# A change to a kernel

A Trainium2 kernel in raw Bass. Each change is traced through the code before it is run; then its result is given, and at the end why.

## The inputs

From the reference program:

~~~python
D_MODEL = 1024
BATCH = 1
SEQ = 256
DEPTH = 2
DEC_BATCH = 8
DEC_SEQ = 4
PAST_LEN = 2048
PAGE_SIZE = 128
SSD_HEAD_DIM = 64
SSD_INNER = D_MODEL
SSD_HEADS = SSD_INNER // SSD_HEAD_DIM
SSD_GROUPS = 2
SSD_HPG = SSD_HEADS // SSD_GROUPS
SSD_STATE = 128
SSD_CONV = 4
SSD_CHUNK = 128
SSD_CONV_DIM = SSD_INNER + 2 * SSD_GROUPS * SSD_STATE
SSD_IN = SSD_INNER + SSD_CONV_DIM + SSD_HEADS
RWKV_HEAD_DIM = 64
RWKV_DIM = D_MODEL
RWKV_HEADS = RWKV_DIM // RWKV_HEAD_DIM
RWKV_DECAY_LORA = 64
RWKV_A_LORA = 64
RWKV_GATE_LORA = 128
RWKV_IN = 3 * RWKV_DIM + RWKV_DECAY_LORA + RWKV_A_LORA + RWKV_GATE_LORA
RWKV_LN_EPS = 64e-5
MLA_HEADS = 8
MLA_NOPE = 128
MLA_ROPE = 64
MLA_QK = MLA_NOPE + MLA_ROPE
MLA_V = 128
MLA_Q_RANK = 512
MLA_KV_RANK = 256
MLA_IN = MLA_Q_RANK + MLA_KV_RANK + MLA_ROPE
MLA_OUT = MLA_HEADS * MLA_V
ROPE_BASE = 10000.0
Q_BLOCK = 128
IN_DIM = SSD_IN + RWKV_IN + MLA_IN
N_BRANCH = 3
D_FF = 2816
FFN_CONV = 3
NORM_EPS = 1e-6
~~~

The reference program's inputs, by name, type and shape:

~~~text
x_prompt: float32 [1, 256, 1024]
x_sample: float32 [8, 4, 1024]
cache_kv_latent: float32 [2, 160, 128, 256]
cache_k_rope: float32 [2, 160, 128, 64]
page_table: int32 [8, 16]
state_ssm: float32 [2, 8, 16, 64, 128]
state_ssm_conv: float32 [2, 8, 3, 1536]
state_rwkv: float32 [2, 8, 16, 64, 64]
state_rwkv_shift: float32 [2, 8, 3328]
state_ffn_conv: float32 [2, 8, 2, 5632]
norm_mix_g: float32 [2, 1024]
w_in: float32 [2, 1024, 6736]
ssd_conv_w: float32 [2, 4, 1536]
ssd_conv_b: float32 [2, 1536]
ssd_dt_bias: float32 [2, 16]
ssd_a_log: float32 [2, 16]
ssd_d: float32 [2, 16]
ssd_norm_g: float32 [2, 1024]
rwkv_shift_mu: float32 [2, 3328]
rwkv_w0: float32 [2, 1024]
rwkv_w_up: float32 [2, 64, 1024]
rwkv_a0: float32 [2, 1024]
rwkv_a_up: float32 [2, 64, 1024]
rwkv_g_up: float32 [2, 128, 1024]
rwkv_k_k: float32 [2, 1024]
rwkv_k_a: float32 [2, 1024]
rwkv_r_k: float32 [2, 16, 64]
rwkv_ln_g: float32 [2, 1024]
rwkv_ln_b: float32 [2, 1024]
mla_q_a_g: float32 [2, 512]
mla_w_q_b: float32 [2, 512, 8, 192]
mla_kv_a_g: float32 [2, 256]
mla_w_kb: float32 [2, 256, 8, 128]
mla_w_vb: float32 [2, 256, 8, 128]
mla_q_norm_g: float32 [2, 192]
mla_k_norm_g: float32 [2, 192]
w_gate: float32 [2, 1024, 3072]
b_gate: float32 [2, 3072]
w_o_ssd: float32 [2, 1024, 1024]
w_o_rwkv: float32 [2, 1024, 1024]
w_o_mla: float32 [2, 1024, 1024]
w_out: float32 [2, 1024, 1024]
norm_ffn_g: float32 [2, 1024]
ffn_w_up: float32 [2, 1024, 5632]
ffn_conv_w: float32 [2, 3, 5632]
ffn_conv_b: float32 [2, 5632]
ffn_w_down: float32 [2, 2816, 1024]
~~~

## The kernel

This version passes the check below. Parts that the changes do not touch are left out, as marked.

~~~python
from contextlib import ExitStack
import numpy as np
import concourse.bass as bass
from concourse import mybir
F32 = mybir.dt.float32
I32 = mybir.dt.int32
F32R = mybir.dt.float32r
ALU = mybir.AluOpType
ACT = mybir.ActivationFunctionType
AX = mybir.AxisListType
ds = bass.ds
P = 128
# ... lines 13 to 16 left out
NB = 8
NS = 4
NSAM = NB * NS
T = SEQ + NSAM
TOK = [(0, 128), (128, 128), (SEQ, NSAM)]
PAGES = 16
NPOOL = 160
# ... lines 24 to 29 left out
HEADS, NOPE, ROPE, QRANK, KVRANK = 8, 128, 64, 512, 256
# ... lines 31 to 120 left out
    def __init__(self, eng, sem, base=0):
        self.eng, self.sem, self.base, self.n = eng, sem, base, 0
# ... lines 123 to 126 left out
class Kit:
# ... lines 128 to 135 left out
    def ldram(self, name):
        a = self.d[name]
        names = "abcdefg"[:len(a.shape) - 1]
        s = a[ds(self.layer, 1)]
        sp = " ".join(names)
        first = f"(l {names[0]})" if names else "l"
        return s.rearrange(f"l {sp} -> {first} {' '.join(names[1:])}")
class Stage:
# ... lines 144 to 150 left out
        self.sems = []
        return self
    def sem(self, name):
        s = self.nc.alloc_semaphore(name + self.tag)
        self.sems.append(s)
        return s
    def sb(self, name, shape, dt=F32):
        return self.ctx.enter_context(self.nc.sbuf_tensor(name + self.tag, shape, dt))
    def ps(self, name, shape, dt=F32):
        return self.ctx.enter_context(self.nc.psum_tensor(name + self.tag, shape, dt))
# ... lines 161 to 176 left out
def bc(ap, n):
    return ap.unsqueeze(len(ap.shape)).to_broadcast(list(ap.shape) + [n])
def load_x(nc, k):
    with Stage(nc) as st:
        x_tm = st.sb("x_tm", [P, 3, D])
        banks = st.ps("x_banks", [P, 8, BANK])
        loaded, transposed, copied = st.sem("x_loaded"), st.sem("x_transposed"), st.sem("x_copied")
        with st.block() as block:
            @block.sync
            def _(sp):
                sp.dma_start(k.const[:, :], k.d["const"]).then_inc(loaded, 16)
                sp.dma_start(x_tm[:, 0:2, :], k.d["x_prompt"].rearrange("o (n p) d -> p (o n) d", p=P)).then_inc(loaded, 16)
                sp.dma_start(x_tm[0:NSAM, 2, :], k.d["x_sample"].rearrange("b t d -> (b t) d")).then_inc(loaded, 16)
            @block.tensor
            def _(pe):
                pe.wait_ge(loaded, 48)
                for d in range(DT):
                    for n, (first, rows) in enumerate(TOK):
                        last = nc.tensor.transpose(banks[:, d, first:first + rows],
                                                   x_tm[0:rows, n, d * P:(d + 1) * P], k.col("ident", 0, rows, rows))
                    last.then_inc(transposed, 1)
            @block.vector
            def _(dve):
                for d in range(DT):
                    dve.wait_ge(transposed, d + 1)
                    nc.vector.tensor_copy(k.xT[:, d, :], banks[:, d, 0:T]).then_inc(copied, 1)
# ... lines 203 to 208 left out
def round_unit(nc, act, ring, heads, loaded, multiplied, rounded, turn, slot, first, per=16, tiles=DT * 2):
# ... lines 210 to 213 left out
def rest_unit(ops, eng, ring, heads, rests, rounded, split, turn, slot, tiles=DT * 2):
# ... lines 215 to 218 left out
    nc.tensor.matmul(out, wh, xh, start=start, stop=False)
    nc.tensor.matmul(out, wh, xl, start=False, stop=False)
    return nc.tensor.matmul(out, wl, xh, start=False, stop=stop)
# ... lines 222 to 225 left out
def mla_project(nc, k):
    w = k.ldram("w_in")
    with Stage(nc) as st:
# ... lines 229 to 243 left out
        banks = st.ps("mla_banks", [P, 8, BANK])
        loaded = [st.sem(f"weights_loaded{i}") for i in range(4)]
# ... lines 246 to 254 left out
            def _(sp):
                for q in range(4):
                    sp.dma_start(ring[:, 0, 2 * q:2 * q + 2, :],
                                 w[2 * q * P:2 * (q + 1) * P, OFF_MLA:OFF_MLA + 256].rearrange("(t p) n -> p t n", p=P)).then_inc(piece_in[q], 16)
                for i in range(1, 3):
                    sp.dma_start(ring[:, i, :, :], w[:, OFF_MLA + 256 * i:OFF_MLA + 256 * (i + 1)].rearrange("(t p) n -> p t n", p=P)).then_inc(loaded[i], 16)
                sp.wait_ge(y_summed, 2)
                for j in range(2):
                    sp.dma_start(ring[:, 3, :, j * ROPE:(j + 1) * ROPE], w[:, OFF_MLA + 768:OFF_MLA + 832].rearrange("(t p) n -> p t n", p=P)).then_inc(loaded[3], 16)
                for buf, name in ((k.w_kb, "mla_w_kb"), (k.w_vb, "mla_w_vb")):
                    sp.dma_start(buf[:, :, :], k.ldram(name).rearrange("(t p) h e -> p t (h e)", p=P)).then_inc(kv_in, 16)
                sp.wait_ge(kv_in, 32)
                sp.wait_ge(lat_kept, 2)
                sp.dma_start(k.ldram("p_kv_latent").rearrange("o (n p) r -> p (o n) r", p=P), lat_tm[:, 0:2, :]).then_inc(stored, 16)
                sp.dma_start(k.ldram("s_kv_latent").rearrange("b t r -> (b t) r"), lat_tm[0:NSAM, 2, :]).then_inc(stored, 16)
                sp.wait_ge(rotated, 3)
                sp.dma_start(k.ldram("p_k_rope").rearrange("o (n p) r -> p (o n) r", p=P), k.kpe_tm[:, 0:2, :]).then_inc(stored, 16)
                sp.dma_start(k.ldram("s_k_rope").rearrange("b t r -> (b t) r"), k.kpe_tm[0:NSAM, 2, :]).then_inc(stored, 16)
                sp.wait_ge(stored, 64)
# ... lines 274 to 427 left out
def mla_qkv(nc, k):
    with Stage(nc) as st:
# ... lines 430 to 435 left out
        ss = st.sb("qk_sumsq", [P, 2, HEADS])
        banks = st.ps("qkv_banks", [P, 8, BANK])
        loaded, made, step = st.sem("weights_loaded"), st.sem("rows_made"), st.sem("dve_step")
# ... lines 439 to 447 left out
            def _(sp):
                sp.dma_start(w_q[:, :, :], k.ldram("mla_w_q_b").rearrange("(t p) h e -> p t (h e)", p=P)).then_inc(loaded, 16)
# ... lines 450 to 569 left out
def mla_prompt(nc, k):
    with Stage(nc) as st:
        s = st.sb("scores", [P, 2, 384])
# ... lines 573 to 575 left out
        banks = st.ps("attn_banks", [P, 8, BANK])
# ... lines 577 to 582 left out
        with st.block() as block:
            @block.sync
            def _(sp):
                sp.wait_ge(row_kept, 12)
                sp.dma_start(k.d["scratch_vec"].rearrange("t n d -> t n d"), rows[:, :, :]).then_inc(rows_out, 16)
                sp.wait_ge(rows_out, 16)
# ... lines 589 to 635 left out
            def _(act):
                def exps(h):
                    b = h % 2
                    act.wait_ge(peaked, h + 1)
                    for qt, (a, z) in enumerate(spans):
                        last = nc.scalar.activation(s[:, b, a:z], s[:, b, a:z], ACT.Exp, bias=top[:, b, qt:qt + 1], accum_out=den[:, b, qt:qt + 1])
                    last.then_inc(exped, 1)
                def keep_turned(h):
                    act.wait_ge(turned, h + 1)
                    if h >= 2:
                        act.wait_ge(out, h - 1)
                    nc.scalar.copy(pT[:, h % 2, :], banks[:, 2 + h % 2, 0:384]).then_inc(t_kept, 1)
                def keep_out(h):
                    act.wait_ge(out, h + 1)
                    nc.scalar.copy(k.o_mla[:, h, 0:SEQ], banks[:, 4 + h % 2, 0:SEQ]).then_inc(o_kept, 1)
                for h in range(HEADS + 2):
                    if h < HEADS:
                        exps(h)
                    if 1 <= h <= HEADS:
                        keep_turned(h - 1)
                    if h >= 2:
                        keep_out(h - 2)
            @block.vector
            def _(dve):
# ... lines 660 to 681 left out
                for h in range(HEADS + 1):
                    if h < HEADS:
                        peaks(h)
                    if h >= 1:
                        norm(h - 1)
                    if h < HEADS:
# ... lines 688 to 693 stand in the diff
        sq = st.sb("new_key_sq", [NSAM, HEADS * NOPE])
        sqp = st.sb("new_rope_sq", [NSAM, ROPE])
        ss, ssp = st.sb("new_key_sumsq", [NSAM, HEADS]), st.sb("new_rope_sumsq", [NSAM, 1])
        mask = st.sb("new_mask", [NSAM, NSAM])
        banks = st.ps("absorb_banks", [P, 8, BANK])
# ... lines 699 to 709 stand in the diff
                    for half in range(2):
                        for i in range(4):
                            last = nc.tensor.transpose(banks[:, 2 * r + half, i * P:(i + 1) * P],
                                                       k.w_kb[:, r, (4 * half + i) * P:(4 * half + i + 1) * P], k.col("ident"))
                        last.then_inc(turned, 1)
                for j in range(2):
                    for t in range(2):
                        last = nc.tensor.matmul(banks[0:NSAM, 5 + j, :], k.ckvT[:, t, SEQ:T], k.w_kb[:, t, j * 512:(j + 1) * 512],
# ... lines 718 to 729 left out
                nc.tensor.matmul(banks[0:NSAM, 7, 0:256], k.kpe_rT[:, SEQ:T], k.qr[0:ROPE, 0, :, :].rearrange("p b c -> p (b c)"),
                                 start=False, stop=True).then_inc(new_made, 1)
            @block.scalar
            def _(act):
                for r in range(2):
                    for half in range(2):
                        act.wait_ge(turned, 2 * r + half + 1)
                        nc.scalar.copy(kbT[:, 4 * half:4 * half + 4, r * P:(r + 1) * P],
                                       banks[:, 2 * r + half, :].rearrange("p (i n) -> p i n", n=P)).then_inc(t_kept, 1)
# ... lines 739 to 748 stand in the diff
                nc.vector.memset(k.new_c[NSAM:2 * NSAM, :], 0.0)
                nc.vector.memset(k.new_c[2 * NSAM:P, :], 0.0)
                nc.vector.memset(k.new_scores[:, :, :], -1e30)
                c(nc.vector.tensor_scalar(mask[:, :], k.col("segtri", rows=NSAM), -1.0, 1e30, ALU.add, ALU.mult))
# ... lines 753 to 756 left out
                for half in range(2):
                    rows = slice(ROPE * half, ROPE * half + ROPE)
# ... lines 759 to 761 left out
                nc.vector.memset(k.qr[ROPE:P, 0, :, :], 0.0)
                nc.vector.memset(k.qr[0:ROPE, 1, :, :], 0.0)
                dve.wait_ge(squared, 2)
                c(nc.vector.tensor_reduce(ss[:, :], sq[:, :].rearrange("p (h e) -> p h e", e=NOPE), AX.X, ALU.add))
# ... lines 766 to 780 stand in the diff
    full = [P, VQ, 64]
    def over_v(n, t):
        return k.vec[:, n, t:t + 1, :].to_broadcast(full)
# ... lines 784 to 804 left out
def cache_attention(nc, k):
    J = PAGES + 1
    LAST = NB - 1
    KW = HEADS * NOPE
    WQ = KW + 64
    KB = (KW + 32) // 3
    LW = KVRANK + 1
# ... lines 812 to 814 left out
    TOTAL, LN, EXP, SCALE, TOP, TURN_TOP, SPREAD, SOFT = 0, 1, 2, 3, 4, 6, 7, 8
    VALUES = {10: (0, 8), 12: (8, J)}
# ... lines 817 to 826 stand in the diff
        free = k.w_kb[:, :, :].rearrange("p a b -> p (a b)")
        def reuse(first, *shape):
# ... lines 829 to 833 left out
        ss = reuse(1088, 2, PAGES, HEADS)
# ... lines 835 to 837 left out
        kpe_sq = k.samT[:, 0:2, :, :].rearrange("p a b c -> p (a b c)").rearrange("p (j c) -> p j c", c=ROPE)
        sq = st.sb("key_sq", [P, 2, KW + 32])
        ssp = st.sb("rope_sumsq", [P, PAGES])
        peak = st.sb("query_max", [32, 1])
        acc = k.qa
# ... lines 843 to 851 stand in the diff
        scaled, topped, top_turned, peaked, spread, shifted, exped = (st.sem(n) for n in (
            "scores_scaled", "page_max_ready", "max_turned", "max_diag_ready", "max_spread", "scores_shifted", "exp_ready"))
# ... lines 854 to 866 left out
        def query_cols(slot):
            return slice(0, 32) if slot == 0 else slice(32 + KW, WQ)
# ... lines 869 to 871 left out
            return (3 * x, 0) if slot == 0 else (3 * x + 2, KB - 32)
        with st.block() as block:
# ... lines 874 to 887 stand in the diff
                                     k.d["scratch_vec"][NS * b:NS * b + NS, n, :].rearrange("t (h d) -> h t d", d=64)).then_inc(rows_back, 16)
                sp.dma_start(k.state[:, :, :], k.ldram("state_rwkv").rearrange("b h v k -> (b h) v k")).then_inc(rows_back, 16)
                with sp.Fori(1, NB // 2) as i:
                    for slot in range(2):
                        for g in range(4):
                            sp.wait_ge(outed, i * (2 * GROUPS) + ((slot - 2) * GROUPS + g // 2 + 1))
                            load(i * 2 + slot, slot, g)
                sp.wait_ge(pool_step, POOL_STEPS)
                sp.dma_start(k.ldram("s_rwkv").rearrange("b h v k -> (b h) v k"), k.state[:, :, :]).then_inc(rwkv_out, 16)
                sp.wait_ge(rwkv_out, 16)
            @block.gpsimd
            def _(pool):
                pool.wait_ge(rows_back, 16 * (6 * NB + 1))
                assert rwkv_sample_pool(nc, k, pool, pool_step) == POOL_STEPS
            @block.tensor
            def _(pe):
                def turn(b, slot, uses, j):
                    if j % 4 == 0:
                        pe.wait_ge(in_l[slot][j // 4], uses * 128 + 128)
                    if not (is_first(b) and j == 0):
                        pe.wait_ge(t_kept, b * PAGES + j)
# ... lines 909 to 915 left out
                def body(b, slot, uses):
                    base = b * PAGES
                    pe.wait_ge(q_split, b + 1)
# ... lines 919 to 940 left out
                def finish(b, slot, at):
# ... lines 942 to 948 left out
                    if at in VALUES:
                        if at == min(VALUES):
                            pe.wait_ge(exped, b + 1)
                        for j in range(*VALUES[at]):
                            g = j % 4
                            c = lat[:, slot, j, :] if j < PAGES else new_c1[:, :]
                            last = nc.tensor.matmul(mbank[32 * g:32 * g + 32, 0:LW], s[:, slot, j, :], c, start=j < 4, stop=j + 4 >= J,
                                                    skip_group_check=True)
                        last.then_inc(outed, 1)
                    if at == FOLD:
                        pe.wait_ge(sums_kept, b + 1)
                        for r in range(2):
                            nc.tensor.matmul(mbank[:, 320 + r * 32:320 + (r + 1) * 32], sums[:, r * P:(r + 1) * P], fold[:, :],
                                             start=True, stop=True, skip_group_check=True)
# ... lines 963 to 969 stand in the diff
                for h in range(HEADS):
                    for r in range(2):
                        last = nc.tensor.matmul(mbank[:, h * 32:(h + 1) * 32], k.w_vb[:, r, h * P:(h + 1) * P],
                                                acc[:, r, :, h * NS:(h + 1) * NS], start=r == 0, stop=r == 1, skip_group_check=True)
# ... lines 974 to 985 stand in the diff
                    if not (is_first(b) and j < 2):
                        act.wait_ge(scored, b * PAGES + (j - 1))
# ... lines 988 to 991 left out
                def body(b, slot, uses):
                    base = b * PAGES
                    for j in range(PAGES):
# ... lines 995 to 1005 left out
                        if j in ROPE_AT:
                            half = ROPE_AT.index(j)
                            for g in range(2 * half, 2 * half + 2):
                                act.wait_ge(in_l[slot][g], uses * 128 + 128)
                            if not (is_first(b) and half == 0):
                                act.wait_ge(rope_sum, b * 2 + half)
                            nc.scalar.activation(kpe_sq[:, :, :], kpe[:, slot, 8 * half:8 * half + 8, :], ACT.Square).then_inc(rope_sq, 1)
                        if not is_first(b):
                            finish(b - 1, 1 - slot, j)
                def finish(b, slot, at):
                    if at == LN:
                        act.wait_ge(tot, b + 1)
                        nc.scalar.activation(ss[:, slot, :, :], ss[:, slot, :, :], ACT.Ln, bias=k.col("eps"), scale=1.0 / QK).then_inc(inverse, 1)
                    if at == EXP:
                        act.wait_ge(inverse, b * 2 + 1)
                        nc.scalar.activation(ss[:, slot, :, :], ss[:, slot, :, :], ACT.Exp, scale=-0.5).then_inc(inverse, 1)
                    if at == NEW:
                        nc.scalar.copy(s[:, slot, PAGES, :], k.new_scores[:, ds(b, 1), :].rearrange("p o c -> p (o c)")).then_inc(new_kept, 1)
# ... lines 1024 to 1032 left out
            @block.vector
            def _(dve):
                nc.vector.memset(lat[:, :, :, KVRANK:LW], 1.0).then_inc(ready, 1)
# ... lines 1036 to 1043 stand in the diff
                    nc.vector.tensor_tensor(wl[:, :, cols], k.qa[:, :, ds(b, 1), :].rearrange("p r o c -> p r (o c)"),
# ... lines 1045 to 1051 stand in the diff
                    nc.vector.tensor_tensor(cl[:, x, :], xbank[:, 0:2 * P], ch[:, x, :].bitcast(F32), ALU.subtract).then_inc(t_kept, 1)
                def body(b, slot, uses):
                    base = b * PAGES
                    for j in range(PAGES):
                        x = j % 2
                        if j + 2 < PAGES:
# ... lines 1058 to 1064 left out
                        nc.vector.tensor_reduce(ss[:, slot, j, :], sq[:, x, f:f + KW].rearrange("p (h e) -> p h e", e=NOPE), AX.X, ALU.add).then_inc(summed, 1)
# ... lines 1066 to 1073 left out
                def finish(b, slot, at):
                    if at == TOTAL:
                        dve.wait_ge(summed, b * PAGES + PAGES)
                        dve.wait_ge(rope_sum, b * 2 + 2)
                        nc.vector.tensor_tensor(ss[:, slot, :, :], ss[:, slot, :, :], bc(ssp[:, :], HEADS), ALU.add).then_inc(tot, 1)
                    if at == SCALE:
                        dve.wait_ge(inverse, b * 2 + 2)
                        dve.wait_ge(taken, b * PAGES + PAGES)
                        sv = s[:, slot, 0:PAGES, :].rearrange("p j (h t) -> p (j h) t", t=NS)
                        nc.vector.tensor_tensor(sv, sv, bc(ss[:, slot, :, :].rearrange("p j h -> p (j h)"), NS), ALU.mult).then_inc(scaled, 1)
# ... lines 1084 to 1090 left out
                    if at == SPREAD:
                        dve.wait_ge(spread, b + 1)
                        nc.vector.tensor_tensor(s[:, slot, :, :], s[:, slot, :, :], mbank[:, 288:320].unsqueeze(1).to_broadcast([P, J, 32]), ALU.subtract).then_inc(shifted, 1)
                    if at == KEEP:
                        dve.wait_ge(outed, b * GROUPS + GROUPS)
                        nc.vector.tensor_copy(sums[:, :], mbank[:, 0:LW]).then_inc(sums_kept, 1)
                    if at == DIVIDE:
# ... lines 1098 to 1100 left out
                        nc.vector.tensor_tensor(acc[:, :, ds(b, 1), :].rearrange("p r o c -> p r (o c)"), mbank[:, 320:384].rearrange("p (r c) -> p r c", r=2),
                                                inv[:, :].unsqueeze(1).to_broadcast([P, 2, 32]), ALU.mult).then_inc(divided, 1)
# ... lines 1103 to 1107 left out
def ssd_project(nc, k):
# ... lines 1109 to 1113 left out
    with Stage(nc) as st:
        ring = st.sb("w_ring", [P, RING, DT * G * P])
        heads, rests = st.sb("w_heads", [P, RING, DT * G * P], F32R), st.sb("w_rests", [P, RING, DT * G * P], F32R)
# ... lines 1117 to 1125 left out
        banks = st.ps("ssd_banks", [P, 8, BANK])
        loaded = [st.sem(f"weights_loaded{r}") for r in range(RING)]
        piece_in = [st.sem(f"first_piece_loaded{q}") for q in range(3)]
        piece_rounded, piece_split = st.sem("first_pieces_rounded"), st.sem("first_pieces_split")
        rounded, split = st.sem("weights_rounded"), st.sem("weights_split")
# ... lines 1131 to 1138 left out
        with st.block() as block:
            @block.sync
            def _(sp):
                for q in range(4):
                    sp.dma_start(piece(ring, q).rearrange("p (t n) -> p t n", n=G * P),
                                 w[2 * q * P:2 * (q + 1) * P, ORDER[0] * G * P:(ORDER[0] + 1) * G * P].rearrange("(t p) n -> p t n", p=P)).then_inc(piece_in[q] if q < 3 else loaded[0], 16)
                for u in range(1, NU + 1):
                    if u >= RING:
                        sp.wait_ge(split, u - RING + 1)
                    sp.dma_start(ring[:, u % RING, :].rearrange("p (t n) -> p t n", n=G * P),
                                 w[:, ORDER[u] * G * P:(ORDER[u] + 1) * G * P].rearrange("(t p) n -> p t n", p=P)).then_inc(loaded[u % RING], 16)
                    if u == RING - 1:
                        sp.wait_ge(normed, 1)
                        for b in range(NB):
                            sp.dma_start(k.d["scratch_y"][NS * b:NS * b + NS, :].rearrange("t (h d) -> h t d", d=64),
                                         k.vec_y[16 * b:16 * b + 16, :, :]).then_inc(y_out, 16)
                    if u == RING:
                        sp.wait_ge(y_out, 16 * NB)
                        sp.dma_start(sam_rows[:, :], k.d["scratch_y"]).then_inc(y_back, 16)
                sp.wait_ge(rows_kept, 3)
                sp.dma_start(k.ldram("p_ssm_conv").rearrange("o j c -> (o j) c"), rows[0:3, :]).then_inc(stored, 16)
                sp.dma_start(k.ldram("s_ssm_conv").rearrange("b j c -> (b j) c"), rows[3:3 + 3 * NB, :]).then_inc(stored, 16)
                sp.wait_ge(stored, 32)
# ... lines 1162 to 1296 left out
def merge(nc, k):
# ... lines 1298 to 1300 left out
    with Stage(nc) as st:
        ring = st.sb("w_ring", [P, RING, 2 * DT * P])
        heads, rests = st.sb("w_heads", [P, RING, 2 * DT * P], F32R), st.sb("w_rests", [P, RING, 2 * DT * P], F32R)
# ... lines 1304 to 1306 left out
        banks = st.ps("merge_banks", [P, 8, BANK])
        loaded = [st.sem(f"weights_loaded{r}") for r in range(RING)]
# ... lines 1309 to 1318 left out
            def _(sp):
                for u in range(NU):
                    r = u % RING
                    if u >= RING:
                        sp.wait_ge(split, u - RING + 1)
                    for g in range(2):
                        if u < N:
                            br, d = u // DT, u % DT
                            src = wg[:, gate_tile(u) * P:(gate_tile(u) + 1) * P] if g == 0 else k.ldram(branches[br][0])[:, d * P:(d + 1) * P]
                        else:
                            d = 2 * (u - N) + g
                            src = k.ldram("w_out")[:, d * P:(d + 1) * P]
                        sp.dma_start(ring[:, r, g * DT * P:(g + 1) * DT * P].rearrange("p (t n) -> p t n", n=P),
                                     src.rearrange("(t p) n -> p t n", p=P)).then_inc(loaded[r], 16)
# ... lines 1333 to 1435 left out
def ffn(nc, k):
# ... lines 1437 to 1439 left out
    with Stage(nc) as st:
        ring = st.sb("w_ring", [P, RING, 2 * DT * P])
        heads, rests = st.sb("w_heads", [P, RING, 2 * DT * P], F32R), st.sb("w_rests", [P, RING, 2 * DT * P], F32R)
# ... lines 1443 to 1451 left out
        banks = st.ps("ffn_banks", [P, 8, BANK])
        loaded = [st.sem(f"weights_loaded{r}") for r in range(RING)]
# ... lines 1454 to 1470 left out
            def _(sp):
                def unit(i, r, first):
                    if not first:
                        sp.wait_ge(split, (i - 1) * RING + r + 1)
                    for g in range(2):
                        sp.dma_start(ring[:, r, g * DT * P:(g + 1) * DT * P].rearrange("p (t n) -> p t n", n=P),
                                     wu[:, ds((i * RING + r) * P + g * D_FF, P)].rearrange("(t p) n -> p t n", p=P)).then_inc(loaded[r], 16)
                rounds(sp, FT, RING, unit)
                for u in range(FT, FT + ND):
                    r, (d, half) = u % RING, down(u)
                    sp.wait_ge(split, u - RING + 1)
                    for q, (t0, t1) in enumerate(((0, 6), (6, HT))):
                        sp.dma_start(ring[:, r, t0 * P:t1 * P].rearrange("p (t n) -> p t n", n=P),
                                     k.ldram("ffn_w_down")[(half * HT + t0) * P:(half * HT + t1) * P, d * P:(d + 1) * P].rearrange(
                                         "(t p) n -> p t n", p=P)).then_inc(loaded[r], 16)
# ... lines 1486 to 1649 left out
        banks = st.ps("x_banks", [P, 6, BANK])
# ... lines 1651 to 1653 left out
            def _(pe):
                for n, (first, rows) in enumerate(TOK):
                    for d in range(DT):
                        last = nc.tensor.transpose(banks[0:rows, 2 * n + d // 4, d % 4 * P:(d % 4 + 1) * P], k.xT[:, d, first:first + rows], k.col("ident"))
                    last.then_inc(turned, 1)
            @block.vector
            def _(dve):
                for n, (first, rows) in enumerate(TOK):
                    dve.wait_ge(turned, n + 1)
                    nc.vector.tensor_copy(x_tm[0:rows, n, :], banks[0:rows, 2 * n:2 * n + 2, :].rearrange("p a n -> p (a n)")).then_inc(kept, 1)
            @block.sync
            def _(sp):
                sp.wait_ge(kept, 3)
                sp.dma_start(k.d["y_prompt"].rearrange("o (n p) d -> p (o n) d", p=P), x_tm[:, 0:2, :]).then_inc(stored, 16)
                sp.dma_start(k.d["y_sample"].rearrange("b t d -> (b t) d"), x_tm[0:NSAM, 2, :]).then_inc(stored, 16)
                sp.wait_ge(stored, 32)
# ... lines 1670 to 1675 left out
        last = nc.tensor.matmul(total, k.col("ones"), sq[:, d, :], start=d == 0, stop=d == DT - 1, skip_group_check=True)
# ... lines 1677 to 1690 left out
def norm_rests(nc, dve, sq, heads, rests, headed, rested):
    for d in range(DT):
        dve.wait_ge(headed, d + 1)
        nc.vector.tensor_tensor(rests[:, d, :], sq[:, d, :], heads[:, d, :].bitcast(F32), ALU.subtract).then_inc(rested, 1)
def rwkv_enter(nc, k):
# ... lines 1696 to 1698 left out
    C = 0.6065306597126334
    r_f, k_f, v_f = k.fT[:, 0:8, :], k.fT[:, 8:16, :], k.fT[:, 16:24, :]
    w = k.ldram("w_in")
# ... lines 1702 to 1708 stand in the diff
    TURN_KK = {11: 0, 13: 1, 17: 2, 21: 3}
    GROW = {12: 0, 14: 1, 18: 2, 22: 3}
    RK = {13: 0, 15: 1, 20: 2, 23: 3}
# ... lines 1712 to 1716 left out
    with Stage(nc) as st:
        ring = st.sb("w_ring", [P, RING, DT * P])
        heads, rests = st.sb("w_heads", [P, RING, DT * P], F32R), st.sb("w_rests", [P, RING, DT * P], F32R)
        lora = st.sb("lora_weights_then_last_rows", [P, RWKV_IN])
        wa_up, g_up, last_rows = lora[:, 0:D], lora[:, D:2 * D], lora[0:1 + NB, :]
        E = st.sb("kk_then_growth", [P, DT, T])
# ... lines 1723 to 1734 left out
        banks = st.ps("u_banks", [P, 8, BANK])
        total, turn_shift = banks[:, 6, 0:T], banks[:, 6, T:T + RT * NB]
        loaded = [st.sem(f"weights_loaded{r}") for r in range(RING)]
        rounded, split = st.sem("weights_rounded"), st.sem("weights_split")
# ... lines 1739 to 1750 left out
        cum_ready, before, to_end, e_before, e_end, samples_kept = (st.sem(n) for n in (
            "decay_sums_ready", "sum_before_ready", "sum_to_end_ready", "exp_before", "exp_to_end", "kk_samples_kept"))
# ... lines 1753 to 1778 left out
        with st.block() as block:
            @block.sync
            def _(sp):
                def unit(s):
# ... lines 1783 to 1785 left out
                    sp.dma_start(ring[:, s % RING, :].rearrange("p (t n) -> p t n", n=P),
                                 w[:, at:at + P].rearrange("(t p) n -> p t n", p=P)).then_inc(loaded[s % RING], 16)
# ... lines 1788 to 1790 left out
                sp.dma_start(shift_rows, k.ldram("state_rwkv_shift")).then_inc(shift_in, 16)
                unit(2)
                sp.dma_start(wa_up[0:64, :], k.ldram("rwkv_w_up")).then_inc(up_in, 16)
                sp.dma_start(wa_up[64:128, :], k.ldram("rwkv_a_up")).then_inc(up_in, 16)
                sp.dma_start(sconv_rows, k.ldram("state_ssm_conv").rearrange("b j c -> (b j) c")).then_inc(states_in, 16)
                sp.dma_start(fconv_rows, k.ldram("state_ffn_conv").rearrange("b j c -> (b j) c")).then_inc(states_in, 16)
                for t in range(1, 4):
                    load_rows(sp, t, params_in)
                sp.dma_start(g_up, k.ldram("rwkv_g_up")).then_inc(up_in, 16)
# ... lines 1800 to 1802 left out
                sp.dma_start(k.ldram("p_rwkv_shift"), last_rows[0:1, :]).then_inc(stored, 16)
                sp.dma_start(k.ldram("s_rwkv_shift"), last_rows[1:1 + NB, :]).then_inc(stored, 16)
# ... lines 1805 to 1905 left out
            def _(act):
                def round_weights(s):
                    r = s % RING
                    act.wait_ge(loaded[r], s // RING * 16 + 16)
# ... lines 1910 to 1933 left out
                def gate(d):
                    act.wait_ge(g_made, d + 1)
# ... lines 1936 to 1945 stand in the diff
                    act.wait_ge(before, p + 1)
                    nc.scalar.activation(two(k.alphaT, p), two(k.alphaT, p), ACT.Exp, scale=-C).then_inc(e_before, 1)
# ... lines 1948 to 1960 left out
                def grow(p):
                    act.wait_ge(alpha_ready, p + 1)
                    nc.scalar.copy(k.samT[:, 4, 2 * p:2 * p + 2, :], two(E, p, slice(SEQ, T))).then_inc(samples_kept, 1)
                    nc.scalar.activation(two(E, p, prompt), two(k.betaT, p), ACT.Exp, scale=C).then_inc(e_neg, 1)
# ... lines 1965 to 1975 left out
                for buf, name in ((k.dt_bias, "ssd_dt_bias"), (k.a_log, "ssd_a_log"), (k.ssd_d, "ssd_d"),
                                  (k.q_gain, "mla_q_norm_g"), (k.k_gain, "mla_k_norm_g")):
                    act.dma_start(buf[:, :], k.d[name][ds(k.layer, 1), :].to_broadcast([P, buf.shape[1]])).then_inc(small_in, 16)
                for s in range(N):
# ... lines 1980 to 1994 left out
                            sigmoids(d)
                    if GATE < s <= GATE + DT:
# ... lines 1997 to 2002 stand in the diff
                        exps(EXPS[s])
                    if s in FACTOR:
# ... lines 2005 to 2021 left out
            def _(dve):
                def weight_rest(s):
                    r = s % RING
                    dve.wait_ge(rounded, s + 1)
                    nc.vector.tensor_tensor(rests[:, r, :], ring[:, r, :], heads[:, r, :].bitcast(F32), ALU.subtract).then_inc(split, 1)
                def norm_rest(d):
                    dve.wait_ge(headed, d + 1)
                    nc.vector.tensor_tensor(k.hl[:, d, :], sq[:, d, :], k.hh[:, d, :].bitcast(F32), ALU.subtract).then_inc(rested, 1)
# ... lines 2030 to 2038 left out
                def scan(p):
# ... lines 2040 to 2044 left out
                    nc.vector.tensor_tensor(two(k.alphaT, p), two(k.betaT, p), two(k.alphaT, p), ALU.subtract).then_inc(before, 1)
                    sums = two(k.betaT, p).rearrange("p d (c n) -> p d c n", n=CH)
                    nc.vector.tensor_tensor(two(k.kendT, p).rearrange("p d (c n) -> p d c n", n=CH), bc(sums[:, :, :, CH - 1], CH),
                                            sums, ALU.subtract).then_inc(to_end, 1)
                def clamp(d):
                    dve.wait_ge(kk_sum, d + 1)
                    nc.vector.tensor_scalar(E[:, d, :], banks[:, 2 + 2 * (d % 2), 0:T], 1e-24, None, ALU.max).then_inc(kk_cut, 1)
# ... lines 2052 to 2059 left out
                def turn_kk(p):
                    dve.wait_ge(kk_ready, p + 1)
                    dve.wait_ge(a_sig, 2 * p + 2)
                    nc.vector.tensor_tensor(two(k.aT, p), two(k.aT, p), two(E, p), ALU.mult).then_inc(b_ready, 1)
                    dve.wait_ge(e_before, p + 1)
                    nc.vector.scalar_tensor_tensor(two(k.alphaT, p), two(E, p, prompt), -1.0, two(k.alphaT, p), ALU.mult, ALU.mult).then_inc(alpha_ready, 1)
# ... lines 2066 to 2075 left out
                def beta(p):
                    dve.wait_ge(rho_ready, p + 1)
                    dve.wait_ge(e_neg, p + 1)
                    nc.vector.tensor_tensor(two(k.betaT, p), two(k.aT, p, prompt), two(E, p, prompt), ALU.mult).then_inc(beta_ready, 1)
# ... lines 2080 to 2082 left out
                def kend(p):
# ... lines 2084 to 2086 left out
                    nc.vector.tensor_tensor(two(k_f, p, prompt), two(k_f, p, prompt), two(E, p, prompt), ALU.mult).then_inc(kap_ready, 1)
# ... lines 2088 to 2139 left out
def rwkv_tiles(nc, k):
    CHUNKS = SEQ // CH
    with Stage(nc) as st:
# ... lines 2143 to 2153 left out
        banks = st.ps("tile_banks", [P, 8, BANK])
# ... lines 2155 to 2192 left out
        def mask(name):
# ... lines 2194 to 2361 left out
            def _(pool):
                for n in range(6):
                    for g in range(2):
                        if n == 0:
                            pool.wait_ge(kept["l"], g + 1)
                        else:
                            pool.wait_ge(made["z"], 2 * (n - 1) + g + 1)
                        nc.gpsimd.tensor_tensor(tiles(Ln, g), tiles(L, g), mask(f"level{n}"), ALU.mult).then_inc(level_in, 1)
# ... lines 2370 to 2426 left out
            def _(sp):
                sp.wait_ge(kept["st"], 2)
                sp.dma_start(k.ldram("p_rwkv").rearrange("o (t h) v k -> (o h v) t k", h=2), state_rows).then_inc(st_out, 16)
                sp.wait_ge(st_out, 16)
def ssd_tiles(nc, k):
    SAM = 2
    cols = [slice(first, first + rows) for first, rows in TOK]
    with Stage(nc) as st:
# ... lines 2435 to 2446 left out
        banks = st.ps("ssd_banks", [P, 8, BANK])
# ... lines 2448 to 2468 left out
        with st.block() as block:
            @block.tensor
            def _(pe):
# ... lines 2472 to 2474 left out
                def four(out, lhs, rhs):
# ... lines 2476 to 2698 left out
            def _(dve):
# ... lines 2700 to 2749 left out
                nc.vector.tensor_tensor(Ms[:, :, :], k.col("segtri", rows=NSAM).unsqueeze(1).to_broadcast([NSAM, 16, NSAM]),
                                        bc(da[0:NSAM, SAM, :], NSAM), ALU.mult).then_inc(steps_in, 1)
# ... lines 2752 to 2765 left out
                nc.vector.tensor_tensor(Ms[:, :, :].rearrange("p (g h) l -> p g h l", g=2), Ms[:, :, :].rearrange("p (g h) l -> p g h l", g=2),
                                        cbs[:, :, :].unsqueeze(2).to_broadcast([NSAM, 2, 8, NSAM]), ALU.mult).then_inc(m_ready, 1)
# ... lines 2768 to 2787 left out
                nc.vector.tensor_tensor(by_head(ssm_T[:, :]), by_head(ssm_T[:, :]), bc(exps[:, 2, 1, :], 64), ALU.mult).then_inc(ssm_decayed, 1)
# ... lines 2789 to 2796 left out
            def _(sp):
                for b in range(NB):
                    sp.dma_start(nat[:, b, :, :], k.ldram("state_ssm")[b:b + 1].rearrange("b (t h) p n -> (b h p) t n", h=2)).then_inc(state_in[b], 16)
                for b in range(NB):
                    sp.wait_ge(nat_ready, b + 1)
                    sp.dma_start(k.ldram("s_ssm")[b:b + 1].rearrange("b (t h) p n -> (b h p) t n", h=2), nat[:, b, :, :]).then_inc(s_out, 16)
                sp.wait_ge(p_kept, 1)
                sp.dma_start(k.ldram("p_ssm").rearrange("o (t h) p n -> (o h p) t n", h=2), xdd[:, 0, :].rearrange("p (t n) -> p t n", n=P)).then_inc(p_out, 16)
                sp.wait_ge(s_out, 16 * NB)
                sp.wait_ge(p_out, 16)
def layer_program(nc, k):
    def sb_in(scope, side="left"):
        return lambda name, shape: scope.enter_context(nc.sbuf_tensor(name, shape, F32, side=side))
    with ExitStack() as lay:
        rw = ExitStack()
        k.fT = sb_in(rw)("fT", [P, RT, T])
        sb = sb_in(lay, "right")
# ... lines 2814 to 2830 left out
        with ExitStack() as ml:
# ... lines 2832 to 2834 left out
            k.w_kb, k.w_vb = sb("w_kb", [P, 2, HEADS * NOPE]), sb("w_vb", [P, 2, HEADS * NOPE])
            k.qa, k.qr = sb("qa", [P, 2, NB, 32]), sb("qr", [P, 2, NB, 32])
            k.new_scores = sb("new_scores", [P, NB, 32])
            with ExitStack() as m1:
                sb = sb_in(m1)
                k.qnT, k.qrT = sb("qnT", [P, HEADS, T]), sb("qrT", [ROPE, HEADS, T])
                with ExitStack() as m2:
                    sb = sb_in(m2)
                    k.cqT = sb("cqT", [P, 4, T])
                    mla_project(nc, k)
                    gates.close()
                    k.knT, k.krT = sb("knT", [P, HEADS, SEQ]), sb("krT", [ROPE, HEADS, SEQ])
# ... lines 2847 to 2858 stand in the diff
            sb = sb_in(sd)
            k.zT, k.xbcT, k.dtT = sb("silu_zT", [P, DT, T]), sb("xbcT", [P, CT, T]), sb("dtT", [SSD_HEADS, T])
# ... lines 2861 to 2864 left out
def hybrid_trunk(nc, dram):
    k = Kit(nc, dram)
    with ExitStack() as ctx:
        def sb(name, shape, dt=F32):
            return ctx.enter_context(nc.sbuf_tensor(name, shape, dt))
# ... lines 2870 to 2878 left out
        k.pages = ctx.enter_context(nc.sbuf_tensor("page_ids", [1, NB * PAGES], I32))
# ... lines 2880 to 2920 left out
~~~

## The check

Each version is built for the chip and then run in the instruction-level simulator with its race detector on. The run must end, and the outputs must be finite and agree with the reference within bounds. A version can fail by a data race, a semaphore race, a deadlock, NaN or inf, wrong values, a read of memory that it has not written, or a refusal by the build. The simulator fills memory that was never written with NaN and refuses most reads of bytes that still belong to an earlier tile.

## Change 1, to the kernel above

~~~diff
--- before.py
+++ after.py
@@ -688,6 +688,13 @@
                         for g in row_groups(h):
                             dve.wait_ge(row_turned, g + 1)
                             nc.vector.tensor_copy(rows[:, g // 2, g % 2 * 512:(g % 2 + 1) * 512], banks[0:NSAM, 6 + g % 2, :]).then_inc(row_kept, 1)
+def load_pages(sp, k, b, slot, g):
+    for j in range(4 * g, 4 * g + 4):
+        page = sp.value_load(k.pages[0:1, ds(b * PAGES + j, 1)], min_val=0, max_val=NPOOL - 1)
+        row = ds(page, 1)
+        sp.dma_start(k.lat[:, slot, j, 0:KVRANK], k.ldram("cache_kv_latent")[row].rearrange("o p r -> (o p) r")).then_inc(k.pages_in[slot][g], 16)
+        sp.dma_start(k.kpe[:, slot, j, :], k.ldram("cache_k_rope")[row].rearrange("o p r -> (o p) r")).then_inc(k.pages_in[slot][g], 16)
+EARLY = 2
 def mla_absorb(nc, k):
     with Stage(nc) as st:
         kbT = st.sb("w_kb_T", [P, HEADS, KVRANK])
@@ -699,11 +706,16 @@
         turned, t_kept, made, qa_kept = st.sem("kb_turned"), st.sem("kb_T_kept"), st.sem("qa_made"), st.sem("qa_kept")
         new_made, squared, summed, inverse, step = (st.sem(n) for n in ("new_keys_made", "new_squared", "new_summed", "new_inverse", "dve_step"))
         page_in = st.sem("page_table_loaded")
+        w_heads, w_split = st.sem("weight_heads_ready"), st.sem("weights_split")
+        keys = slice(32, 32 + HEADS * NOPE)
+        k.pages_in = [[nc.alloc_semaphore(f"latents_loaded{i}_{g}{st.tag}") for g in range(4)] for i in range(2)]
         with st.block() as block:
             @block.sync
             def _(sp):
                 sp.dma_start(k.pages[:, :], k.d["page_table"].rearrange("b (o n) -> o (b n)", o=1)).then_inc(page_in, 16)
                 sp.wait_ge(page_in, 16)
+                for g in range(EARLY):
+                    load_pages(sp, k, 0, 0, g)
             @block.tensor
             def _(pe):
                 for r in range(2):
@@ -739,10 +751,15 @@
                 act.wait_ge(new_made, 1)
                 nc.scalar.activation(sq[:, :], banks[0:NSAM, 5:7, :], ACT.Square).then_inc(squared, 1)
                 nc.scalar.activation(sqp[:, :], k.kpe_tm[0:NSAM, 2, :], ACT.Square, accum_out=ssp[:, :]).then_inc(squared, 1)
+                nc.scalar.copy(k.wh[:, :, keys], k.w_kb[:, :, :]).then_inc(w_heads, 1)
                 act.wait_ge(summed, 1)
                 nc.scalar.activation(ss[:, :], ss[:, :], ACT.Ln, bias=k.col("eps", rows=NSAM), scale=1.0 / QK).then_inc(inverse, 1)
                 act.wait_ge(inverse, 1)
                 nc.scalar.activation(ss[:, :], ss[:, :], ACT.Exp, scale=-0.5).then_inc(inverse, 1)
+            @block.gpsimd
+            def _(pool):
+                pool.wait_ge(w_heads, 1)
+                nc.gpsimd.tensor_tensor(k.wl[:, :, keys], k.w_kb[:, :, :], k.wh[:, :, keys].bitcast(F32), ALU.subtract).then_inc(w_split, 1)
             @block.vector
             def _(dve):
                 c = Chain(dve, step)
@@ -766,15 +783,10 @@
                 nc.vector.tensor_scalar(ss[:, :], ss[:, :], ssp[:, 0:1], None, ALU.add).then_inc(summed, 1)
                 dve.wait_ge(inverse, 2)
                 dve.wait_ge(new_made, 2)
-                for b in range(NB):
-                    out = k.new_scores[0:NSAM, b, :].rearrange("p (h t) -> p h t", h=HEADS)
-                    last = nc.vector.tensor_tensor(out, banks[0:NSAM, 7, b * 32:(b + 1) * 32].rearrange("p (h t) -> p h t", h=HEADS),
-                                                   bc(ss[:, :], NS), ALU.mult)
-                c(last)
-                for b in range(NB):
-                    out = k.new_scores[0:NSAM, b, :].rearrange("p (h t) -> p h t", h=HEADS)
-                    last = nc.vector.tensor_tensor(out, out, mask[:, b * NS:(b + 1) * NS].unsqueeze(1).to_broadcast([NSAM, HEADS, NS]), ALU.add)
-                c(last)
+                scores = k.new_scores[0:NSAM, :, :].rearrange("p b (h t) -> p b h t", h=HEADS)
+                c(nc.vector.tensor_tensor(scores, banks[0:NSAM, 7, 0:NB * 32].rearrange("p (b h t) -> p b h t", b=NB, h=HEADS),
+                                          bc(ss[:, :], NS).unsqueeze(1).to_broadcast([NSAM, NB, HEADS, NS]), ALU.mult))
+                c(nc.vector.tensor_tensor(scores, scores, mask[:, :].rearrange("p (b t) -> p b t", b=NB).unsqueeze(2).to_broadcast([NSAM, NB, HEADS, NS]), ALU.add))
 def rwkv_sample_pool(nc, k, pool, step):
     c = Chain(pool, step)
     R, W, K, V, KK, KKA = range(6)
@@ -817,10 +829,9 @@
     GROUPS = len(VALUES)
     KEEP, FOLD, DIVIDE = 13, 14, 15
     with Stage(nc) as st:
-        lat = st.sb("latents", [P, 2, PAGES, LW])
-        kpe = st.sb("rope_keys", [P, 2, PAGES, ROPE])
+        lat, kpe = k.lat, k.kpe
         ch, cl = st.sb("latent_T_head", [P, 2, KVRANK], F32R), st.sb("latent_T_rest", [P, 2, KVRANK], F32R)
-        wh, wl = st.sb("w_kb_head", [P, 2, WQ], F32R), st.sb("w_kb_rest", [P, 2, WQ], F32R)
+        wh, wl = k.wh, k.wl
         new_c1 = st.sb("new_c_and_one", [P, LW])
         sums = st.sb("latent_sums", [P, LW])
         fold = st.sb("fold_groups", [P, 32])
@@ -843,9 +854,9 @@
         kbank = st.ps("key_banks", [P, 6, BANK])
         xbank = st.ps("turn_bank", [P, BANK])
         mbank = st.ps("misc_bank", [P, BANK])
-        in_l = [[st.sem(f"latents_loaded{i}_{g}") for g in range(4)] for i in range(2)]
-        w_heads, w_split, q_headed, q_split = (st.sem(n) for n in (
-            "weight_heads_ready", "weights_split", "query_heads_ready", "query_split"))
+        in_l = k.pages_in
+        st.sems += [loaded for slot in in_l for loaded in slot]
+        q_headed, q_split = st.sem("query_heads_ready"), st.sem("query_split")
         turned, headed, t_kept, keyed, scored, squared, summed, taken = (st.sem(n) for n in (
             "page_turned", "page_head_ready", "page_T_ready", "page_keys_made", "page_scored", "page_squared", "page_summed", "page_scores_kept"))
         rope_sq, rope_sum, tot, inverse = (st.sem(n) for n in ("rope_squared", "rope_summed", "sumsq_total", "inverse_root"))
@@ -874,14 +885,11 @@
             @block.sync
             def _(sp):
                 def load(b, slot, g):
-                    for j in range(4 * g, 4 * g + 4):
-                        page = sp.value_load(k.pages[0:1, ds(b * PAGES + j, 1)], min_val=0, max_val=NPOOL - 1)
-                        row = ds(page, 1)
-                        sp.dma_start(lat[:, slot, j, 0:KVRANK], k.ldram("cache_kv_latent")[row].rearrange("o p r -> (o p) r")).then_inc(in_l[slot][g], 16)
-                        sp.dma_start(kpe[:, slot, j, :], k.ldram("cache_k_rope")[row].rearrange("o p r -> (o p) r")).then_inc(in_l[slot][g], 16)
+                    load_pages(sp, k, b, slot, g)
                 for slot in range(2):
                     for g in range(4):
-                        load(slot, slot, g)
+                        if slot or g >= EARLY:
+                            load(slot, slot, g)
                 for b in range(NB):
                     for n in range(6):
                         sp.dma_start(k.vec[16 * b:16 * b + 16, n, :, :],
@@ -963,7 +971,6 @@
                         nc.tensor.matmul(mbank[:, 384:416], sums[:, KVRANK:LW].to_broadcast([P, P]), fold[:, :],
                                          start=True, stop=True, skip_group_check=True).then_inc(folded, 1)
                 turn(0, 0, 0, 0)
-                pe.wait_ge(w_split, 1)
                 pe.wait_ge(ready, 4)
                 seqs(pe, body, finish)
                 pe.wait_ge(divided, NB)
@@ -974,12 +981,10 @@
                 last.then_inc(vmade, 1)
             @block.scalar
             def _(act):
-                nc.scalar.copy(wh[:, :, 32:32 + KW], k.w_kb[:, :, :]).then_inc(w_heads, 1)
                 def query(b, slot):
                     nc.scalar.copy(wh[:, :, query_cols(slot)], k.qa[:, :, ds(b, 1), :].rearrange("p r o c -> p r (o c)")).then_inc(q_headed, 1)
                 query(0, 0)
                 query(1, 1)
-                act.wait_ge(w_split, 1)
                 def head(b, j):
                     x = j % 2
                     act.wait_ge(turned, b * PAGES + (j + 1))
@@ -1036,8 +1041,6 @@
                 nc.vector.memset(new_c1[:, KVRANK:LW], 1.0).then_inc(ready, 1)
                 nc.vector.tensor_copy(new_c1[:, 0:KVRANK], k.new_c[:, :]).then_inc(ready, 1)
                 nc.vector.tensor_reduce(fold[:, :], k.col("ident").rearrange("p (g c) -> p c g", g=4), AX.X, ALU.add).then_inc(ready, 1)
-                dve.wait_ge(w_heads, 1)
-                nc.vector.tensor_tensor(wl[:, :, 32:32 + KW], k.w_kb[:, :, :], wh[:, :, 32:32 + KW].bitcast(F32), ALU.subtract).then_inc(w_split, 1)
                 def query_rest(b, slot):
                     dve.wait_ge(q_headed, b + 1)
                     cols = query_cols(slot)
@@ -1045,7 +1048,6 @@
                                             wh[:, :, cols].bitcast(F32), ALU.subtract).then_inc(q_split, 1)
                 query_rest(0, 0)
                 query_rest(1, 1)
-                dve.wait_ge(w_split, 1)
                 def rest(b, j):
                     x = j % 2
                     dve.wait_ge(headed, b * PAGES + (j + 1))
@@ -1702,7 +1704,8 @@
     LORA = {2: range(0, 4), 3: range(4, 8)}
     SCAN = {3: 0, 5: 1, 7: 2, 9: 3}
     SQUARE, CLAMP, GATE = 3, 4, 4
-    ROOT = {8: 0, 13: 1}
+    LOG = {8: 0, 13: 1}
+    ROOT = {9: 0, 14: 1}
     EXPS = {9: 0, 10: 1, 11: 2, 12: 3}
     FACTOR = {8: 0, 10: 1, 15: 2, 17: 3}
     KK = {10: 0, 12: 1, 16: 2, 19: 3}
@@ -1936,10 +1939,12 @@
                     bank = banks[:, 3 + 2 * (d % 2), :]
                     nc.scalar.copy(k.gT[:, d, :], bank[:, 0:SEQ])
                     nc.scalar.copy(k.sam_gate[:, d, :], bank[:, SEQ:T]).then_inc(g_kept, 1)
-                def root(half):
+                def log(half):
                     four = E[:, 4 * half:4 * half + 4, :]
                     act.wait_ge(kk_cut, 4 * half + 4)
                     nc.scalar.activation(four, four, ACT.Ln).then_inc(root_log, 1)
+                def root(half):
+                    four = E[:, 4 * half:4 * half + 4, :]
                     act.wait_ge(root_log, half + 1)
                     nc.scalar.activation(four, four, ACT.Exp, scale=-0.5).then_inc(root_ready, 1)
                 def exps(p):
@@ -1997,6 +2002,8 @@
                         gate(s - GATE - 1)
                     if s - 1 in LAST:
                         keep_last(*LAST[s - 1])
+                    if s in LOG:
+                        log(LOG[s])
                     if s in ROOT:
                         root(ROOT[s])
                     if s in EXPS:
@@ -2847,12 +2854,18 @@
                     k.v_tm = sb("v_prompt_tm", [P, 2, HEADS * NOPE])
                     mla_qkv(nc, k)
                     mla_prompt(nc, k)
+                k.vec_y = sb_in(lay, "right")("vec_y", [P, NS, 64])
+                first_pages = ExitStack()
+                sb = sb_in(first_pages, "right")
+                k.lat, k.kpe = sb("latents", [P, 2, PAGES, KVRANK + 1]), sb("rope_keys", [P, 2, PAGES, ROPE])
+                k.wh, k.wl = (first_pages.enter_context(nc.sbuf_tensor(n, [P, 2, HEADS * NOPE + 64], F32R, side="right")) for n in ("w_kb_head", "w_kb_rest"))
                 mla_absorb(nc, k)
             sb = sb_in(ml)
-            k.vec, k.vec_y = sb("vec", [P, 6, NS, 64]), sb_in(lay, "right")("vec_y", [P, NS, 64])
+            k.vec = sb("vec", [P, 6, NS, 64])
             k.vec_sa = sb("vec_sa", [P, 64])
             k.state, k.state_tmp = sb("rwkv_state", [P, 64, 64]), sb("rwkv_state_tmp", [P, VQ, 64])
             cache_attention(nc, k)
+            first_pages.close()
         sb = sb_in(lay)
         k.yT = sb("ssd_yT", [P, DT, T])
         with ExitStack() as sd:
~~~

### Trace

1. The hunks in order.
- New `load_pages` and `EARLY = 2`: four pages into `k.lat[:, slot, j, 0:KVRANK]` and `k.kpe`, on `k.pages_in[slot][g]`.
- `mla_absorb` head: semaphores `w_heads` and `w_split`, `keys = 32:1056`, eight `k.pages_in` from `nc.alloc_semaphore`; SP loads groups 0 and 1 of sequence 0.
- `mla_absorb` ACT and a new gpsimd block: `k.wh` head copy, `k.wl` rest.
- `mla_absorb` DVE: sixteen small `new_scores` operations become two.
- `cache_attention`: `lat, kpe, wh, wl` come from `k`; `in_l = k.pages_in`; `st.sems` extended.
- SP there skips slot 0, g 0 and 1; three waits on `w_split`, one on `w_heads` and the head/rest pair go.
- `rwkv_enter`: `root` is split into `log` at {8, 13} and `root` at {9, 14}.
- `layer_program`: `vec_y`, `lat`, `kpe`, `wh`, `wl` are allocated on the right before `mla_absorb`; `first_pages.close()` follows `cache_attention`.

2. Page counts. `load_pages(sp, k, 0, 0, 0)` reads entries 0..3 and issues 8 DMAs of 16, so `pages_in[0][0]` reaches 128; g = 1 gives 128 on `pages_in[0][1]`. In `cache_attention`, slot 0 skips g 0, 1 and loads g 2, 3; slot 1 loads all four. So all eight stand at 128. `pe.wait_ge(in_l[slot][j // 4], uses * 128 + 128)` asks 128 at uses 0. The first trip, `i = 1` of the `Fori`, loads sequence 2 into slot 0 for all g, giving 256, asked at uses 1. The last, i = 3, gives 512 at uses 3. Nothing loads twice and nothing is missed.

3. Is the page table ready before `value_load`? `sp.wait_ge(page_in, 16)` stands before the new loop and one DMA feeds it. Closed.

4. Early DMAs may be in flight when the `mla_absorb` stage ends. Are their semaphores cleared there? They are made with `nc.alloc_semaphore`, not `st.sem`, so they are not in that stage's `sems`; they join the list only through `st.sems += [...]` in `cache_attention`, where PE and ACT wait for every group. The body of the stage exit is left out, but what it can know of is its own list. The name carries `st.tag`, and is made once per call.

5. May the bytes of those DMAs belong to something else meanwhile? `k.lat` and `k.kpe` are held by `first_pages` until after `cache_attention`. `k.vec`, `k.state` and the stage's tiles are new allocations, so they cannot overlap. `nc.vector.memset(lat[:, :, :, KVRANK:LW], 1.0)` touches column 256 only; the DMAs write 0..255. Column 256 is read by PE after `pe.wait_ge(ready, 4)`. The earlier holders of the bytes were used in stages that have ended.

6. `k.wh` and `k.wl` widths. The allocation is 8·128 + 64 = 1088 = `WQ`. `keys` is 32:1056; `query_cols` gives 0:32 and 1056:1088. All columns have a writer: keys in `mla_absorb`, queries in `query` and `query_rest`. `pe.wait_ge(q_split, b + 1)` covers the query rests.

7. ACT's new copy reads `k.w_kb`, which PE also reads: reads only. It sits after the `sqp` activation and before `act.wait_ge(summed, 1)`. DVE's sum needs `squared` 2, issued earlier, so there is no cycle. Pool waits `w_heads` 1 before reading `wh`; its operands are all in SBUF, so the Trainium skill's rule that GpSimd cannot touch PSUM is kept. The operands have the dtypes the removed DVE instruction had.

8. `w_split` has no waiter now. What orders Pool's write of `k.wl` before PE's read, and Pool's read of `w_kb` before `reuse` writes there in `cache_attention`? Only the end of the block and stage. That code is left out. In the printed code `load_x` writes `k.xT` with `then_inc(copied, 1)`, no wait on `copied` is printed, and later stages read `k.xT`; the stage end therefore appears to order engine work. No line printed says Pool is excluded from it. This is the riskiest reliance.

9. Removed waits. PE's `w_split` guarded key rests, now made one stage earlier. ACT's and DVE's `w_split` kept writes into the reused `w_kb` from overtaking its readers; both readers have moved to the earlier stage. `dve.wait_ge(w_heads, 1)` went with its instruction. `w_heads` and `w_split` are no longer named anywhere in the printed part of `cache_attention`.

10. New scores. `scores` is [32, 8, 8, 4], with element b·32 + h·4 + t, equal to the old `[b]` view. In0 is 256 columns of bank 7 in the same split. In1 is `bc(ss, NS)` = [32, 8, 4], broadcast over b: strides 0, 1, 0. Mask: [32, 8, 4] to [32, 8, 1, 4], broadcast over h, giving mask column b·4 + t as before. For b = 7, h = 7, t = 3: columns 255, 7 and 31. Is the rank legal? Partition plus three free dimensions; `ssd_tiles` runs a `tensor_tensor` with [NSAM, 2, 8, NSAM] and a middle broadcast, the same rank. Only one input is in PSUM. The first call's `c` orders the in-place second.

11. `rwkv_enter`. At s = 8 `log(0)` waits `kk_cut` 4 and sets `root_log` 1. At s = 9 `root(0)` waits 1 and sets `root_ready`; then `exps(0)`. At s = 13 `log(1)` waits `kk_cut` 8 and sets `root_log` 2; at 14 `root(1)` follows. Does a consumer come sooner? `KK` starts at 10 for pair 0 and at 16 for pair 2, after 9 and 14. `FACTOR[8]` now precedes `root(0)` on ACT; its body is left out. If it needed pair 0's normalised key, made at step 10, ACT at step 8 would already have blocked its own steps 9 and 10, so it does not hang on that. `grow` overwrites E for pair 0 at 12 and pair 1 at 14, which `log(1)` and `root(1)` (columns 4..7) do not touch. `grow(1)` needs `turn_kk(1)` at 13, fed by half 0. No cycle appears.

12. Space. Moved earlier are lat 32896, kpe 8192, wh and wl 17408 and `vec_y` 1024 bytes. In `cache_attention` the same buffers existed, so that total does not grow. In `mla_absorb`, indented inside `m1`, `qnT` and `qrT` (18432), `kbT` (8192) and about 4.5 KiB of small tiles stand beside them. `cache_attention` stands beside vec 6144, state 16384, sq 8448, ch and cl 4096 and more, above 39 KB. So `mla_absorb` is the smaller of the two. Right-hand order: `vec_y` first, then `first_pages`, closed first: last in, first out.

13. No printed line yields a fault. The riskiest new access is Pool's `k.wl` write, read by PE one stage later with nothing but the stage end between; the line that supports it is `load_x`'s unwaited `copied`. The early page DMAs are closed by `in_l[slot][j // 4]` with `uses * 128 + 128`. The forecast is a pass, with the remaining doubt in the unseen stage exit and in a left-out `rwkv_enter` body.

Verdict before the run: it passes the check (chance of passing: 82 in 100).

### Result

The version failed with a semaphore race.

~~~text
SemaphoreRace: SP (I-5799) clears semaphore 127:weights_split_7 from 1 to 0 but is not ordered after these increments of it, which may then land after it:
  Pool (I-5755) (incremented it to 1)
~~~

## Trying a fix

SP (I-5799) clears semaphore 127, `weights_split_7`, from 1 to 0; the increment to 1 is Pool's (I-5755). It is the `w_split` made in `mla_absorb`, raised once by `.then_inc(w_split, 1)` on the `k.wl` subtraction. The change moved that increment into this stage and deleted the three `w_split` waits, so no engine waits for it. Pool waits `w_heads`, issues the subtraction and reaches the block's end; likely the left-out stage exit then clears its `sems` on SP, while the increment may still be outstanding. A repair needs a wait for 1 or an explicit drain of Pool before the clear. SP suits: it clears and has only page loads here. `w_heads` has Pool's wait; every `pages_in` group has PE's.

~~~diff
--- before.py
+++ after.py
@@ -717,4 +717,5 @@
                 for g in range(EARLY):
                     load_pages(sp, k, 0, 0, g)
+                sp.wait_ge(w_split, 1)
             @block.tensor
             def _(pe):
~~~

With `sp.wait_ge(w_split, 1)` after the early loads, the clear follows the counted increment in SP's own order. Pool needs `w_heads` from ACT, and no printed ACT or PE wait depends on SP, so no cycle appears. No count or byte changes. The next stage's engines are ordered through the block's end, likely a barrier. A hidden second fault in the early page loads or the split `root` remains possible, but the patch should pass. Chance of passing: 86 in 100.

The patched version passed the check.

The run confirms that an SP wait for `w_split` ends the race; it was not run on a chip, and it does not test the left-out stage exit, about which the try says only "likely". The patch cures the fault: the clear now follows Pool's completed subtraction. That PE's later read of `k.wl` comes after SP's wait still rests on the left-out end of the block. It gives up only that SP could finish its block before Pool. "has only page loads here" is wrong: SP also loads the page table into `k.pages`.

## Why change 1 failed

The rule, stated by the message, is that a clear must be ordered after every earlier increment. Before the change the waits of PE, ACT and DVE in `cache_attention` supplied that order. On a chip (not run) a late increment could leave 1 in a cleared semaphore. What harm that would do is unclear.

The trace in hindsight. Step 8 went wrong. It had the right place: "`w_split` has no waiter now", and asked what orders Pool's write. It then closed on `load_x`, where no wait on `copied` is printed, as a sign that "the stage end therefore appears to order engine work". That precedent is vector work and shows nothing about a semaphore that Pool raises, and lines 203 to 208, right after that increment, are left out and may hold the wait. The question was asked of `k.wl` and `w_kb` only, never of the semaphore itself, which `st.sem` puts in the stage's `sems`; step 4 had used that very fact to show that the page semaphores, made with `nc.alloc_semaphore`, are not in the list.

The printed code was enough for suspicion: elsewhere final work is waited for, as in `sp.wait_ge(stored, 64)`, and Pool's own `pool_step` is waited for by SP. Step 9 counted the removed waits by the data they guarded and missed that they also observed the increment. Step 13 repeated the precedent. The counts in step 2 stand.

To carry over. When a change moves an increment or drops a wait on its semaphore, check that every increment of the semaphore is still ordered before its clear, by a wait that counts it, by a wait for something ordered after it, or by a drain of the engine that makes it.
